# A change to a kernel

A Trainium2 kernel in Tile. Each change is traced through the code before it is run; then its result is given, and at the end why.

## The inputs

From the reference program:

~~~python
D_MODEL = 1024
BATCH = 1
SEQ = 256
DEPTH = 2
EPS = 1e-6
HEAD_DIM = 64
ATTN_Q_HEADS = 8
ATTN_KV_HEADS = 2
ATTN_GROUP = ATTN_Q_HEADS // ATTN_KV_HEADS
ATTN_WIDTH = ATTN_Q_HEADS * HEAD_DIM
KV_WIDTH = ATTN_KV_HEADS * HEAD_DIM
WINDOW = 128
ATTN_BLOCK = WINDOW
ROPE_THETA = 10000.0
SSM_HEADS = 8
SSM_HEAD_DIM = 64
SSM_WIDTH = SSM_HEADS * SSM_HEAD_DIM
SSM_GROUPS = 2
SSM_HEADS_PER_GROUP = SSM_HEADS // SSM_GROUPS
SSM_STATE = 128
CONV_WIDTH = 4
CONV_CH = SSM_WIDTH + 2 * SSM_GROUPS * SSM_STATE
CHUNK = 128
MIX_WIDTH = ATTN_WIDTH + SSM_WIDTH
IN_WIDTH = ATTN_WIDTH + 2 * KV_WIDTH + SSM_WIDTH + CONV_CH + SSM_HEADS
IN_SPLITS = [ATTN_WIDTH,
             ATTN_WIDTH + KV_WIDTH,
             ATTN_WIDTH + 2 * KV_WIDTH,
             ATTN_WIDTH + 2 * KV_WIDTH + SSM_WIDTH,
             ATTN_WIDTH + 2 * KV_WIDTH + SSM_WIDTH + CONV_CH]
FFN_DIM = 2816
N_EXPERTS = 8
TOP_K = 2
EXPERT_DIM = 3584
MOE_BLOCK = 256
N_DENSE = (DEPTH + 1) // 2
~~~

The reference program's inputs, by name, type and shape:

~~~text
x: float32 [1, 256, 1024]
c: float32 [1, 1024]
positions: int32 [1, 256]
ada_w: float32 [2, 1024, 6144]
ada_b: float32 [2, 6144]
norm_mix_g: float32 [2, 1024]
norm_ffn_g: float32 [2, 1024]
w_in: float32 [2, 1024, 2312]
w_out: float32 [2, 1024, 1024]
attn_sinks: float32 [2, 8]
conv_w: float32 [2, 4, 1024]
conv_b: float32 [2, 1024]
dt_bias: float32 [2, 8]
a_log: float32 [2, 8]
d_skip: float32 [2, 8]
ssm_norm_g: float32 [2, 512]
ffn_w_gate: float32 [1, 1024, 2816]
ffn_w_up: float32 [1, 1024, 2816]
ffn_w_down: float32 [1, 2816, 1024]
router_w: float32 [1, 1024, 8]
moe_w_gate: float32 [1, 8, 1024, 3584]
moe_w_up: float32 [1, 8, 1024, 3584]
moe_w_down: float32 [1, 8, 3584, 1024]
final_norm_g: float32 [1024]
~~~

## The kernel

This version passes the check below. Parts that the changes do not touch are left out, as marked.

~~~python
import numpy as np
from contextlib import ExitStack
import concourse.bass as bass
import concourse.tile as tile
from concourse import mybir
F32 = mybir.dt.float32
F32R = mybir.dt.float32r
I32 = mybir.dt.int32
U32 = mybir.dt.uint32
AF = mybir.ActivationFunctionType
OP = mybir.AluOpType
AX = mybir.AxisListType
P = 128
D = 1024
KT = D // P
T = 256
# ... lines 17 to 20 left out
NE = 8
# ... lines 22 to 24 left out
RAW = 2080
# ... lines 26 to 29 left out
def two_pi_parts():
    left = 2.0 * np.pi
    parts = []
# ... lines 33 to 40 left out
class Weight:
    def __init__(self, parts, nk, width):
        self.parts, self.half, self.width = parts, nk // 2, width
# ... lines 44 to 47 left out
    def hi(self, k, a=0, b=None):
        return self._at(0, k)[:, a:b]
    def lo(self, k, a=0, b=None):
        return self._at(1, k)[:, a:b]
class Stream:
    def __init__(self, nc, raw_pool, split_pool, units):
        self.nc, self.raw_pool, self.split_pool, self.units = nc, raw_pool, split_pool, units
        self.loaded = 0
        self.consumed = 0
        self.done = [False] * len(units)
        self.tiles = {}
        self.parts = {}
        self.next = 0
        self.split_to = 0
        self.split_unit = None
        self.split_half = 0
        self.split_count = 0
        self.used_count = 0
    def pump(self):
        while self.consumed < len(self.units) and self.done[self.consumed]:
            self.consumed += 1
        while self.loaded < len(self.units) and self.loaded < self.consumed + RAW_BUFS:
            u = self.units[self.loaded]
            t = self.raw_pool.tile([P, RAW], F32, name="raw")
            for a, b, src in u["loads"]:
                n = len(src.shape) - 1
                dst = t[:, a:b]
                if n == 2:
                    dst = dst.rearrange("p (k f) -> p k f", k=src.shape[1])
# ... lines 77 to 79 left out
    def _split(self):
# ... lines 81 to 92 left out
        hi = self.split_pool.tile([P, RAW // 2], F32R, name="hi")
        lo = self.split_pool.tile([P, RAW // 2], F32R, name="lo")
# ... lines 95 to 111 left out
        while j not in self.parts or len(self.parts[j]) < 2:
# ... lines 113 to 126 left out
def trunk(ctx, tc, x, c, positions, ada_w, ada_b, norm_mix_g, norm_ffn_g, w_in, w_out, attn_sinks,
# ... lines 128 to 130 left out
    V, A, G, PE = nc.vector, nc.scalar, nc.gpsimd, nc.tensor
    const = ctx.enter_context(tc.tile_pool(name="const", bufs=1))
    raw_pool = ctx.enter_context(tc.tile_pool(name="raws", bufs=RAW_BUFS))
    split_pool = ctx.enter_context(tc.tile_pool(name="splits", bufs=SPLIT_BUFS))
    act = ctx.enter_context(tc.tile_pool(name="act", bufs=1))
    psum = ctx.enter_context(tc.tile_pool(name="psum", bufs=1, space=bass.MemoryType.PSUM))
    def ps(tag):
        return psum.tile([P, 512], F32, name="ps_" + tag, tag=tag, bufs={"w": 3, "m": 3, "d": 1, "a": 1}[tag])
    def bcast_rows(src, n, off=0):
# ... lines 140 to 142 left out
        units.append(dict(kind="w", tag=tag, loads=loads, n=n))
    def add_cols(tag, w2d, c0, width):
        for kh in range(2):
            src = w2d[kh * 512:(kh + 1) * 512, c0:c0 + width].rearrange("(k p) f -> p k f", p=P)
            add_w(tag, [(0, 4 * width, src)], 4 * width)
    def add_rows(tag, w2d, r0, nrow):
        src = w2d[r0:r0 + nrow * P, :].rearrange("(k p) f -> p k f", p=P)
        add_w(tag, [(0, nrow * D, src)], nrow * D)
    def add_ada(l, g, k):
        units.append(dict(kind="raw", tag=("ada", l, g, k), n=2048,
                          loads=[(0, 2048, ada_w[l, k * P:(k + 1) * P, g * 2048:(g + 1) * 2048])]))
    WIN = [("bc", 1792, 520), ("x", 1280, 512), ("q", 0, 512), ("kv", 512, 256), ("z0", 768, 256), ("z1", 1024, 256)]
    def win_units(l):
        out_ = []
        for tag, c0, width in WIN:
            if width == 256:
                src = w_in[l, :, c0:c0 + width].rearrange("(k p) f -> p k f", p=P)
                out_.append(lambda s=src, t=tag: add_w((t, l), [(0, 8 * 256, s)], 8 * 256))
            else:
                for kh in range(2):
                    src = w_in[l, kh * 512:(kh + 1) * 512, c0:c0 + width].rearrange("(k p) f -> p k f", p=P)
                    out_.append(lambda s=src, t=tag, w=width: add_w((t, l), [(0, 4 * w, s)], 4 * w))
        return out_
    FCH = [(i * 512, min(512, FFN - i * 512)) for i in range((FFN + 511) // 512)]
    def ffn_units():
        out_ = []
        for ci, (c0, w) in enumerate(FCH):
            for half in range(0, w, 256):
                for wt, tag in ((ffn_w_gate[0], "g"), (ffn_w_up[0], "u")):
                    src = wt[:, c0 + half:c0 + half + 256].rearrange("(k p) f -> p k f", p=P)
                    out_.append(lambda s=src, t=tag: add_w((t, "ffn"), [(0, 2048, s)], 2048))
                src = ffn_w_down[0, c0 + half:c0 + half + 256, :].rearrange("(k p) f -> p k f", p=P)
                out_.append(lambda s=src: add_w(("d", "ffn"), [(0, 2048, s)], 2048))
        return out_
    def add_ada_half(l, part, k2):
        src = ada_w[l, k2 * 2 * P:(k2 + 1) * 2 * P, 4096 + part * D:4096 + (part + 1) * D].rearrange("(k p) f -> p k f", p=P)
        units.append(dict(kind="raw", tag=("adah", l, part, k2), n=2048, loads=[(0, 2048, src)]))
# ... lines 180 to 183 left out
    for k in range(KT):
# ... lines 185 to 187 left out
    for k in range(KT):
        add_ada(0, 1, k)
    for k2 in range(4):
        add_ada_half(0, 0, k2)
    wo_units(0)
    for k2 in range(4):
        add_ada_half(0, 1, k2)
    n_ffn = 3 * FFN // 256
    n_late = 3 * KT
    ada_at = [(i + 1) * n_late // n_ffn - i * n_late // n_ffn for i in range(n_ffn)]
    n = 0
    for i, f in enumerate(ffn_units()):
        f()
        for _ in range(ada_at[i]):
            add_ada(1, n // KT, n % KT)
            n += 1
    for f in win_units(1):
        f()
    wo_units(1)
    def add_down(e, ch):
        for hf in range(2):
# ... lines 209 to 214 stand in the diff
            if pend_d is not None:
                add_down(*pend_d)
            pend_d = (e, ch)
    add_down(*pend_d)
    S = Stream(nc, raw_pool, split_pool, units)
    xtok = act.tile([P, 2, D], F32, name="xtok", tag="A8")
    for b in range(2):
        nc.sync.dma_start(xtok[:, b, :], x[0, b * P:(b + 1) * P, :])
    rows1 = act.tile([P, P], F32, name="rows1", tag="sq", bufs=3)
    rows2 = act.tile([P, P], F32, name="rows2", tag="sq", bufs=3)
    o = 0
    col = {}
    for nm, t, n in (("nmg", norm_mix_g, 16), ("nfg", norm_ffn_g, 16), ("ng", ssm_norm_g, 8),
                     ("cb", conv_b, 16), ("cw", conv_w, 64), ("fg", final_norm_g, 8)):
        src = bass.AP(tensor=t.tensor, offset=t.offset, ap=[[P, n], [1, P]])
        nc.scalar.dma_start(rows1[o:o + n, :], src)
# ... lines 231 to 235 left out
    small = const.tile([P, 4, DEPTH * 8], F32)
# ... lines 237 to 239 left out
    pos_i = const.tile([P, 2], I32)
    nc.scalar.dma_start(pos_i, bass.AP(tensor=positions.tensor, offset=positions.offset, ap=[[1, P], [P, 2]]))
    ifr = const.tile([P, 32], F32)
    nc.scalar.dma_start(ifr, bcast_rows(inv_freq, 32))
    rw = const.tile([P, KT, NE], F32)
    nc.scalar.dma_start(rw, router_w[0].rearrange("(k p) e -> p k e", p=P))
    jp = const.tile([P, P], F32)
    G.iota(jp, pattern=[[1, P]], base=0, channel_multiplier=-1, allow_small_or_imprecise_dtypes=True)
    iota_t = const.tile([P, T], F32)
    G.iota(iota_t, pattern=[[1, T]], base=0, channel_multiplier=0, allow_small_or_imprecise_dtypes=True)
    ident = const.tile([P, P], F32)
    V.tensor_scalar(ident, jp, 0.0, None, op0=OP.is_equal)
    tri = const.tile([P, P], F32)
    V.tensor_scalar(tri, jp, 0.0, None, op0=OP.is_ge)
    before = const.tile([P, P], F32)
    V.tensor_scalar(before, jp, 0.0, None, op0=OP.is_gt)
    BF = mybir.dt.bfloat16
    amask2 = const.tile([P, 2, T], BF)
    amask4 = const.tile([P, 4, P], BF)
    dmask4 = const.tile([P, 4, P], BF)
    identb = const.tile([P, P], BF)
# ... lines 261 to 267 left out
    ones = const.tile([P, P], F32)
    V.memset(ones, 1.0)
    sel4 = const.tile([P, 1], F32)
    V.memset(sel4, 1.0 / 32.0)
    tok1 = const.tile([P, 2], F32)
    G.iota(tok1, pattern=[[P, 2]], base=1, channel_multiplier=1, allow_small_or_imprecise_dtypes=True)
    vt = const.tile([P, P], F32)
    p = ps("w")
    PE.transpose(p[:, 0:P], rows1, ident)
    PE.transpose(p[:, P:P + 104], rows2[0:104, :], ident[0:104, 0:104])
    V.tensor_copy(vt, p[:, 0:P])
    adab = const.tile([P, 96], F32)
    V.tensor_copy(adab, p[:, P + 8:P + 104])
    aneg = const.tile([P, DEPTH * 8], F32)
    A.activation(aneg, alog_bc, AF.Exp)
    V.tensor_scalar(aneg, aneg, -1.0, None, op0=OP.mult)
    ct = const.tile([P, KT], F32)
    A.activation(ct, p[:, P:P + 8], AF.Silu)
    xT = const.tile([P, KT, T], F32)
    for b in range(2):
        for h in range(2):
            p = ps("w")
            for k in range(4):
                PE.transpose(p[:, k * P:(k + 1) * P], xtok[:, b, (4 * h + k) * P:(4 * h + k + 1) * P], ident)
            V.tensor_copy(xT[:, 4 * h:4 * h + 4, b * P:(b + 1) * P], p.rearrange("p (k t) -> p k t", k=4))
    cs2 = const.tile([P, 2, 2, 64], F32)
    posf = const.tile([P, 2], F32)
# ... lines 295 to 299 left out
    for w_ in range(2):
# ... lines 301 to 303 left out
        V.tensor_scalar(kk, ang, 1.0 / (2.0 * np.pi), quarter, op0=OP.mult, op1=OP.add)
        V.tensor_scalar(kk, kk, MAGIC, -MAGIC, op0=OP.add, op1=OP.add)
        r = act.tile([P, 2, 32], F32, name="rr", tag="t1c")
        V.scalar_tensor_tensor(r, kk, -tp[0], ang, op0=OP.mult, op1=OP.add)
        for part in tp[1:]:
            V.scalar_tensor_tensor(r, kk, -part, r, op0=OP.mult, op1=OP.add)
        lim = 3.1415925
        V.tensor_scalar(r, r, quarter * 2.0 * np.pi, lim, op0=OP.add, op1=OP.min)
        V.tensor_scalar(r, r, -lim, None, op0=OP.max)
        if w_ == 0:
            A.activation(cs2[:, 0, :, 0:32], r, AF.Sin)
            V.tensor_copy(cs2[:, 0, :, 32:64], cs2[:, 0, :, 0:32])
# ... lines 316 to 325 stand in the diff
        j, t = S.take_raw(("ada", l, g, k))
        if k == 0:
            ada_ps[0] = ps("a")
        p = ada_ps[0]
        for i in range(4):
            PE.matmul(p[32 * i:32 * i + 32, :], ct[:, k:k + 1].to_broadcast([P, 32]), t[:, i * 512:(i + 1) * 512],
                      start=(k == 0), stop=(k == KT - 1))
        S.release(j)
        if k == KT - 1:
            ada_out(l, g, p)
    ada_acc = {}
    def ada_late(l, g, k):
        j, t = S.take_raw(("ada", l, g, k))
        if k == 0:
            ada_acc[g] = act.tile([P, 2048], F32, name="adacc", tag=("A8", "B8", "xbc")[g])
# ... lines 341 to 344 left out
        if k == KT - 1:
# ... lines 346 to 349 left out
    def ada_out(l, g, p):
        r = act.tile([P, 512], F32, name="adar", tag="adar")
        A.activation(r, p, AF.Copy)
        p2 = ps("a")
        for i in range(4):
            PE.transpose(p2[:, i * P:(i + 1) * P], r[:, i * P:(i + 1) * P], ident)
# ... lines 356 to 358 left out
    def ada_half(l, part, k2):
        j, t = S.take_raw(("adah", l, part, k2))
        if k2 == 0:
            ada_ps[0] = ps("a")
        p = ada_ps[0]
        for k in range(2):
            kk = k2 * 2 + k
            for i in range(2):
                q = k * 2 + i
                PE.matmul(p[32 * q:32 * q + 32, :], ct[:, kk:kk + 1].to_broadcast([P, 32]),
                          t[:, k * D + i * 512:k * D + (i + 1) * 512], start=(k2 == 0), stop=(k2 == 3))
        S.release(j)
        if k2 == 3:
# ... lines 372 to 378 left out
            dst = modT[l][:, o0:o0 + 8].rearrange("p (c j) -> p c j", c=2)
            V.tensor_tensor(dst, pv[:, 0:2, :], adab[:, l * 48 + o0:l * 48 + o0 + 8].rearrange("p (c j) -> p c j", c=2), op=OP.add)
            V.tensor_tensor(dst, pv[:, 2:4, :], dst, op=OP.add)
    def mod(l, i):
        return modT[l][:, i * 8:(i + 1) * 8]
# ... lines 384 to 399 left out
    class Norm:
        def __init__(self):
            self.p = None
        def add(self, k):
            if self.p is None:
                self.p = ps("m")
            sq = act.tile([P, T], F32, name="sq", tag="sq", bufs=3)
            A.activation(sq, xT[:, k, :], AF.Square)
            i = k % 4
            PE.matmul(self.p[32 * i:32 * i + 32, 0:T], ones[:, 0:32], sq, start=(k < 4), stop=(k >= 4))
        def rstd(self):
            part = act.tile([P, T], F32, name="npart", tag="kT")
            A.activation(part, self.p[:, 0:T], AF.Copy)
            p2 = ps("m")
            for b in range(2):
                PE.matmul(p2[:, b:b + 1], part[:, b * P:(b + 1) * P], sel4, start=True, stop=True)
            return rsqrt(p2[:, 0:2], 1.0 / D, 2, "n")
        def rstd_bc(self):
            y = self.rstd()
            p3 = ps("m")
            for b in range(2):
                PE.matmul(p3[:, b * P:(b + 1) * P], y[:, b:b + 1].to_broadcast([P, P]), ident, start=True, stop=True)
            return p3[:, 0:T]
    def make_amp(l, which):
        amp = act.tile([P, KT], F32, name="amp", tag="amp", bufs=2)
# ... lines 425 to 431 stand in the diff
        sh = mod(l, 3 * which)
        for k in range(KT):
# ... lines 434 to 441 stand in the diff
        PE.matmul(o_, s_hi, m_hi, start=start, stop=False, skip_group_check=True)
        PE.matmul(o_, s_hi, m_lo, start=False, stop=False, skip_group_check=True)
        PE.matmul(o_, s_lo, m_hi, start=False, stop=stop, skip_group_check=True)
    chains = []
    def spawn(gen):
        chains.append([gen, 0])
    def tick(n=1):
        for _ in range(n):
            for ch in list(chains):
                if ch[1] > 0:
                    ch[1] -= 1
                    continue
# ... lines 454 to 458 left out
    def drain():
        while chains:
            tick()
    def feat_tile(l, h, tag, width, extra):
        hi, lo = h
        b0, b1 = ps("w"), ps("w")
        bx = ps("m") if extra else None
        for kh in range(2):
            w = S.take((tag, l), 4)
            for hf in range(2):
                if extra:
                    for k in (2 * hf, 2 * hf + 1):
                        kk_ = kh * 4 + k
                        mm3(bx[0:8, 0:T], w.hi(k, 512, 520), w.lo(k, 512, 520), hi[:, kk_, :], lo[:, kk_, :],
                            kk_ == 0, kk_ == KT - 1)
                for i in range(4):
                    b = (b0, b1)[i // 2][:, (i % 2) * T:(i % 2 + 1) * T]
                    for k in (2 * hf, 2 * hf + 1):
                        kk_ = kh * 4 + k
                        mm3(b, w.hi(k, i * P, (i + 1) * P), w.lo(k, i * P, (i + 1) * P), hi[:, kk_, :], lo[:, kk_, :],
                            kk_ == 0 and i % 2 == 0, kk_ == KT - 1)
# ... lines 480 to 484 left out
    def tok_tile(l, h, tag, width):
        hi, lo = h
        bs = [ps("w"), ps("w")]
        nk = 2048 // width
        for kh in range(KT // nk):
            w = S.take((tag, l), nk)
            for hf in range(2):
                for b in range(2):
                    for k in range(hf * nk // 2, (hf + 1) * nk // 2):
                        kk_ = kh * nk + k
# ... lines 495 to 505 left out
    def mixer(l, h):
        xbc = act.tile([P, 8, T], F32, name="xbc", tag="xbc")
# ... lines 508 to 526 left out
        hp = act.tile([P, 512], F32, name="hp", tag="hp")
        dt = dv[:, 5, :]
        def rope(src, nh, b, dst):
# ... lines 530 to 539 left out
            if nh == 8:
                dv_, a_, b_ = (t.rearrange(f, g=2, d=64) for t, f in ((dst, "p (i g d) -> p g i d"),
# ... lines 542 to 547 left out
        def k_chain(bs):
# ... lines 549 to 556 left out
            late["kT"] = act.tile([P, T], F32, name="kT", tag="kT")
            A.activation(late["kT"], p[:, 0:T], AF.Copy)
            ready.add("k")
        def attn_unit(n, g, hf):
            kT = late["kT"]
            nk = T if n else P
            nh = 2 if n else 4
            sm = act.tile([P, 512], F32, name="sm", tag="sm", bufs=4)
# ... lines 565 to 567 left out
            PE.matmul(bk, identb, (amask2 if n else amask4).rearrange("p a b -> p (a b)"), start=True, stop=False,
                      skip_group_check=True)
# ... lines 570 to 575 left out
            mx, es, rs, rd = (st[:, i_, 0:nh] for i_ in range(4))
# ... lines 577 to 592 left out
            p_ = ps("m")
# ... lines 594 to 638 left out
        def conv(b0, b1, base):
            for i in range(4):
                src = (b0, b1)[i // 2][:, (i % 2) * T:(i % 2 + 1) * T]
# ... lines 642 to 711 left out
        def decay(ch, g):
            bc = ps("m")
            PE.matmul(bc, identb, dmask4.rearrange("p a b -> p (a b)"), start=True, stop=False, skip_group_check=True)
            for h4 in range(4):
                hh = ch * 8 + g * 4 + h4
                PE.matmul(bc[:, h4 * P:(h4 + 1) * P], dta[:, hh:hh + 1].to_broadcast([P, P]), tri, start=False, stop=True,
                          skip_group_check=True)
# ... lines 719 to 721 left out
            for h4 in range(4):
                hh = ch * 8 + g * 4 + h4
# ... lines 724 to 773 left out
        def ssm_out(g):
# ... lines 775 to 787 left out
            p_ = ps("m")
            for i in range(2):
                for ch in range(2):
                    o_ = i * T + ch * P
                    PE.transpose(p_[:, o_:o_ + P], yg[:, ch, i * P:(i + 1) * P], ident)
# ... lines 793 to 795 left out
            for i in range(2):
                m_ = 4 + g * 2 + i
                gcol = vt[:, col["ng"] + l * 4 + g * 2 + i:][:, 0:1]
                A.activation(mhi[:, m_, :], p_[:, i * T:(i + 1) * T], AF.Copy, scale=gcol)
                V.scalar_tensor_tensor(mlo[:, m_, :], p_[:, i * T:(i + 1) * T], gcol, mhi[:, m_, :].bitcast(F32),
                                       op0=OP.mult, op1=OP.subtract)
# ... lines 802 to 806 left out
        spawn(k_chain(tok_tile(l, h, "kv", 256)))
        for g in range(2):
            spawn(ssm_out(g))
            spawn(mix_chain(g))
        for g in range(2):
            bz = tok_tile(l, h, f"z{g}", 256)
            for b in range(2):
                A.activation(zs[:, b, g * 256:(g + 1) * 256], bz[b][:, 0:256], AF.Silu)
            ready.add(("z", g))
        mhi = act.tile([P, KT, T], F32R, name="mx_hi", tag="act_hi")
        mlo = act.tile([P, KT, T], F32R, name="mx_lo", tag="act_lo")
# ... lines 818 to 830 stand in the diff
                for m_ in range(8):
                    b = banks[m_ // 2][:, (m_ % 2) * T:(m_ % 2 + 1) * T]
                    mm3(b, w.hi(k, m_ * P, (m_ + 1) * P), w.lo(k, m_ * P, (m_ + 1) * P), mhi[:, kk_, :], mlo[:, kk_, :],
                        n == 0 and k == 0 and m_ % 2 == 0, last)
# ... lines 835 to 840 stand in the diff
                tick()
        assert not chains
    def ffn(h, fill):
        hi, lo = h
        fill = list(fill)
        dn = [ps("w"), ps("w"), ps("w"), ps("d")]
        nh = FFN // 256
        count = [0]
        def filler():
            count[0] += 1
            for _ in range(ada_at[count[0] - 1]):
                fill.pop(0)()
        def proj(tag, i):
            b = ps("m")
            w = S.take((tag, "ffn"), 8)
            for hf in range(2):
                for m_ in range(2):
                    for k in range(4 * hf, 4 * hf + 4):
                        mm3(b[:, m_ * T:(m_ + 1) * T], w.hi(k, m_ * P, (m_ + 1) * P), w.lo(k, m_ * P, (m_ + 1) * P),
                            hi[:, k, :], lo[:, k, :], k == 0 and m_ == 0, k == KT - 1)
                S.used()
            filler()
            return b
        def down(i, hh, hl):
            w = S.take(("d", "ffn"), 2)
            for k in range(2):
                for m_ in range(8):
                    mm3(dn[m_ // 2][:, (m_ % 2) * T:(m_ % 2 + 1) * T], w.hi(k, m_ * P, (m_ + 1) * P),
                        w.lo(k, m_ * P, (m_ + 1) * P), hh[:, k, :], hl[:, k, :],
                        i == 0 and k == 0 and m_ % 2 == 0, i == nh - 1 and k == 1)
                S.used()
            filler()
        for i in range(nh):
            g = proj("g", i)
            u = proj("u", i)
            sg = act.tile([P, 512], F32, name="sg", tag="rm", bufs=2)
            A.activation(sg, g, AF.Silu)
            V.tensor_tensor(sg, sg, u, op=OP.mult)
            hh = act.tile([P, 2, T], F32R, name="hh", tag="mt", bufs=2)
            hl = act.tile([P, 2, T], F32R, name="hl", tag="pt", bufs=2)
            sgv = sg.rearrange("p (a b) -> p a b", a=2)
            A.activation(hh, sgv, AF.Copy)
            V.tensor_tensor(hl, sgv, hh.bitcast(F32), op=OP.subtract)
            down(i, hh, hl)
        assert not fill
        return dn
    def overflow(cnt_i, slot, gfull, htok_h, htok_l):
        ecol = act.tile([P, 1], F32, name="ecol", tag="ecol")
        V.memset(ecol, 0.0)
        cnt = nc.values_load(cnt_i[0:1, 0:1], min_val=0, max_val=T)
        with tc.If(cnt > CAP):
            with tc.For_i(0, NE, 1) as e:
                overflow_expert(e, ecol, slot, gfull, htok_h, htok_l)
    def overflow_expert(e, ecol, slot, gfull, htok_h, htok_l):
# ... lines 895 to 899 left out
        oh = act.tile([P, 2, P], F32, name="ooh", tag="kr")
# ... lines 901 to 906 left out
        V.tensor_scalar(ecol, ecol, 1.0, None, op0=OP.add)
        p_ = ps("m")
        for b in range(2):
            PE.matmul(p_[:, 0:2], oh[:, b, :], mvo[:, b, :], start=(b == 0), stop=(b == 1))
        info = act.tile([P, 2], F32, name="oinfo", tag="oinfo")
        V.tensor_copy(info, p_[:, 0:2])
        xg = act.tile([P, KT, P], F32, name="oxg", tag="act_hi")
        for k in range(KT):
            p_ = ps("m")
            n = 0
            for src in (htok_h, htok_l):
                for b in range(2):
                    PE.matmul(p_[:, 0:P], src[:, b, k * P:(k + 1) * P].bitcast(F32), oh[:, b, :], start=(n == 0), stop=(n == 3))
                    n += 1
            V.tensor_copy(xg[:, k, :], p_[:, 0:P])
        def load(w, r0, c0):
            t = act.tile([P, 512], F32, name="ow", tag="rm", bufs=2)
# ... lines 924 to 926 left out
        for ch in range(7):
            gu = []
            for w in (moe_w_gate, moe_w_up):
                b = ps("w")
                for k in range(KT):
                    PE.matmul(b, xg[:, k, :], load(w, k * P, ch * 512), start=(k == 0), stop=(k == KT - 1))
                gu.append(b)
            sg = act.tile([P, 512], F32, name="osg", tag="mt", bufs=2)
            A.activation(sg, gu[0], AF.Silu)
            V.tensor_tensor(sg, sg, gu[1], op=OP.mult)
            p_ = ps("m")
            for j in range(4):
                PE.transpose(p_[:, j * P:(j + 1) * P], sg[:, j * P:(j + 1) * P], ident)
            ht = act.tile([P, 512], F32, name="oht_", tag="pt", bufs=2)
            V.tensor_copy(ht, p_)
            for j in range(4):
                for n in range(2):
                    PE.matmul(y[n], ht[:, j * P:(j + 1) * P], load(moe_w_down, ch * 512 + j * P, n * 512),
                              start=(ch == 0 and j == 0), stop=(ch == 6 and j == 3))
        ys = []
        for n in range(2):
            ys.append(act.tile([P, 512], F32, name="oys", tag="qr", bufs=2))
            V.tensor_scalar(ys[n], y[n], info[:, 1:2], None, op0=OP.mult)
        oht = act.tile([P, T], F32, name="ooht", tag="kT")
        V.tensor_scalar(info[:, 0:1], info[:, 0:1], -1.0, None, op0=OP.add)
        V.tensor_scalar(oht, iota_t, info[:, 0:1], None, op0=OP.is_equal)
        for m_ in range(KT):
# ... lines 954 to 1066 stand in the diff
            for j in range(4):
                PE.transpose(p_[:, j * P:(j + 1) * P], sg[:, j * P:(j + 1) * P], ident)
            hh = act.tile([P, 4, P], F32R, name="hh", tag="mt", bufs=2)
            hl = act.tile([P, 4, P], F32R, name="hl", tag="pt", bufs=2)
            pv = p_.rearrange("p (j s) -> p j s", j=4)
            A.activation(hh, pv, AF.Copy)
            V.tensor_tensor(hl, pv, hh.bitcast(F32), op=OP.subtract)
            return hh, hl
        def down(e, ch, y, hh, hl):
            for hf in range(2):
                w = S.take(("d", e), 2)
                for k in range(2):
                    for n_ in range(2):
                        j = hf * 2 + k
                        mm3(y[n_], hh[:, j, :], hl[:, j, :], w.hi(k, n_ * 512, (n_ + 1) * 512),
                            w.lo(k, n_ * 512, (n_ + 1) * 512), ch == 0 and j == 0, ch == 6 and j == 3)
                    S.used()
        def combine(e, y):
            gcol = inf[:, e, 1:2]
            yh, yl = [], []
            for n_ in range(2):
                yh.append(act.tile([P, 512], F32R, name="yh", tag="sm", bufs=4))
                yl.append(act.tile([P, 512], F32R, name="yl", tag="sm", bufs=4))
                A.activation(yh[n_], y[n_], AF.Copy, scale=gcol)
                V.scalar_tensor_tensor(yl[n_], y[n_], gcol, yh[n_].bitcast(F32), op0=OP.mult, op1=OP.subtract)
            oht = act.tile([P, T], F32R, name="oht", tag="kr")
            idx = act.tile([P, 1], F32, name="idx", tag="idx")
            V.tensor_scalar(idx, inf[:, e, 0:1], -1.0, None, op0=OP.add)
            V.tensor_scalar(oht, iota_t, idx, None, op0=OP.is_equal)
            def piece(m2):
                p_ = ps("m")
                for k in range(2):
                    m_ = m2 * 2 + k
                    c0 = m_ % 4 * P
                    PE.matmul(p_[:, k * T:(k + 1) * T], yh[m_ // 4][:, c0:c0 + P], oht, start=True, stop=False)
                    PE.matmul(p_[:, k * T:(k + 1) * T], yl[m_ // 4][:, c0:c0 + P], oht, start=False, stop=True)
                for k in range(2):
                    m_ = m2 * 2 + k
# ... lines 1105 to 1124 stand in the diff
                V.tensor_tensor(sg, sg, u, op=OP.mult)
                if prev is not None:
                    _, pe_, pch, py = prev
                    down(pe_, pch, py, hh, hl)
                    if pch == 6:
# ... lines 1130 to 1137 stand in the diff
        hh, hl = transp(prev[0])
        down(prev[1], prev[2], prev[3], hh, hl)
        return combine(prev[1], prev[3])
    norm = Norm()
    for k in range(KT):
        norm.add(k)
    for k in range(KT):
        ada_step(0, 0, k)
    amp = make_amp(0, 0)
    h = modulate(norm, 0, 0, amp)
    m = mixer(0, h)
    for k in range(KT):
        ada_step(0, 1, k)
        tick()
    for k2 in range(4):
        ada_half(0, 0, k2)
        tick()
    norm = Norm()
    out_proj(0, m, norm)
    amp = make_amp(0, 1)
    h = modulate(norm, 0, 1, amp)
    for k2 in range(4):
        ada_half(0, 1, k2)
    dn = ffn(h, [lambda n=n: ada_late(1, n // KT, n % KT) for n in range(n_late)])
    norm = Norm()
    for m_ in range(8):
        V.scalar_tensor_tensor(xT[:, m_, :], dn[m_ // 2][:, (m_ % 2) * T:(m_ % 2 + 1) * T], mod(0, 5)[:, m_:m_ + 1],
                               xT[:, m_, :], op0=OP.mult, op1=OP.add)
        norm.add(m_)
    amp = make_amp(1, 0)
# ... lines 1168 to 1178 stand in the diff
        norm.add(2 * m2)
        norm.add(2 * m2 + 1)
    fgb = act.tile([P, D], F32, name="fgb", tag="B8")
    nc.scalar.dma_start(fgb, bcast_rows(final_norm_g, D))
    rt = norm.rstd()
    ot = act.tile([P, 2, D], F32, name="ot", tag="A8")
    for b in range(2):
        for hf in range(2):
            p_ = ps("w")
            for k in range(4):
                PE.transpose(p_[:, k * P:(k + 1) * P], xT[:, hf * 4 + k, b * P:(b + 1) * P], ident)
            sl = slice(hf * 512, (hf + 1) * 512)
            V.scalar_tensor_tensor(ot[:, b, sl], p_, rt[:, b:b + 1], fgb[:, sl], op0=OP.mult, op1=OP.mult)
            nc.sync.dma_start(out[0, b * P:(b + 1) * P, sl], ot[:, b, sl])
# ... lines 1193 to 1197 left out
def kernel(**inputs):
# ... lines 1199 to 1202 left out
    for name in _INS:
        a = np.ascontiguousarray(inputs[name])
        arrays["in_" + name] = a
        args.append(nc.dram_tensor("in_" + name, a.shape, mybir.dt.from_np(a.dtype), kind="ExternalInput").ap())
    f = inv_freq_table()
    arrays["in_inv_freq"] = f
    args.append(nc.dram_tensor("in_inv_freq", f.shape, mybir.dt.from_np(f.dtype), kind="ExternalInput").ap())
    args.append(nc.dram_tensor("out_0", (1, T, D), F32, kind="ExternalOutput").ap())
# ... lines 1211 to 1214 left out
~~~

## The check

Each version is built for the chip and then run in the instruction-level simulator with its race detector on. The run must end, and the outputs must be finite and agree with the reference within bounds. A version can fail by a data race, a semaphore race, a deadlock, NaN or inf, wrong values, a read of memory that it has not written, or a refusal by the build. The simulator fills memory that was never written with NaN and refuses most reads of bytes that still belong to an earlier tile. Tile gives a tile its slot at its first write; tiles of one tag take their slots in the order in which the code first writes them, while other ready work may be reordered; a deadlock over slots is found when the kernel is built. The race detector takes semaphore waits and drains, with what follows from them, as order. Queue order serves between TensorE's matmuls and transposes, except in the row-tile case below; on another engine it does not order a compute instruction's write after an earlier compute instruction's read, whatever the distance. It also counts as data races, when nothing orders them, two engines on one PSUM bank and 32-partition quadrant, reads included; two matmuls from different row tiles of one tiling mode into one bank and quadrant; and two Pool instructions in which different Q7 cores both read or both write the same 16 partitions, the cores being counted from each operand's start partition. A wait on an engine's compute instruction covers its earlier compute instructions. Most reads of SBUF or PSUM bytes last written under another tensor's name are refused, padding included.

## Change 1, to the kernel above

~~~diff
--- before.py
+++ after.py
@@ -209,6 +209,9 @@
             add_rows(("d", e), moe_w_down[0, e], ch * 512 + hf * 256, 2)
     pend_d = None
     for e in range(NE):
+        if e == 4:
+            add_down(*pend_d)
+            pend_d = None
         for ch in range(7):
             for wt, tag in ((moe_w_gate, "g"), (moe_w_up, "u")):
                 add_cols((tag, e), wt[0, e], ch * 512, 512)
@@ -316,10 +319,6 @@
         else:
             A.activation(cs2[:, 1, :, 32:64], r, AF.Sin)
             V.tensor_scalar(cs2[:, 1, :, 0:32], cs2[:, 1, :, 32:64], -1.0, None, op0=OP.mult)
-    rwh = const.tile([P, KT, NE], F32R)
-    rwl = const.tile([P, KT, NE], F32R)
-    A.activation(rwh, rw, AF.Copy)
-    V.tensor_tensor(rwl, rw, rwh.bitcast(F32), op=OP.subtract)
     modT = [const.tile([P, 48], F32, name=f"modT{l}") for l in range(DEPTH)]
     ada_ps = {}
     def ada_step(l, g, k):
@@ -425,7 +424,7 @@
         g = vt[:, col["nmg" if which == 0 else "nfg"] + l * 8:][:, 0:8]
         V.scalar_tensor_tensor(amp, mod(l, 3 * which + 1), 1.0, g, op0=OP.add, op1=OP.mult)
         return amp
-    def modulate(norm, l, which, amp, full=None):
+    def modulate(norm, l, which, amp):
         r = norm.rstd_bc()
         hi = act.tile([P, KT, T], F32R, name="act_hi", tag="act_hi")
         lo = act.tile([P, KT, T], F32R, name="act_lo", tag="act_lo")
@@ -434,8 +433,6 @@
             t = act.tile([P, T], F32, name="nt", tag="sq", bufs=3)
             V.scalar_tensor_tensor(t, xT[:, k, :], amp[:, k:k + 1], r, op0=OP.mult, op1=OP.mult)
             A.activation(hi[:, k, :], t, AF.Identity, bias=sh[:, k:k + 1])
-            if full is not None:
-                V.tensor_scalar(full[:, k, :], t, sh[:, k:k + 1], None, op0=OP.add)
             V.scalar_tensor_tensor(lo[:, k, :], t, sh[:, k:k + 1], hi[:, k, :].bitcast(F32), op0=OP.add, op1=OP.subtract)
         return hi, lo
     def mm3(o_, s_hi, s_lo, m_hi, m_lo, start, stop):
@@ -818,13 +815,15 @@
         mixed.extend((mhi, mlo))
         ready.add("win")
         return mhi, mlo, ready
-    def out_proj(l, m, norm):
+    def out_proj(l, m, norm, route=None):
         mhi, mlo, ready = m
         banks = [ps("w"), ps("w"), ps("w"), ps("d")]
         for n, kp in enumerate(WO_ORDER):
             while (("mix", kp) if kp < 2 else ("ssm", kp - 2)) not in ready:
                 tick()
             w = S.take(("wo", l), 2)
+            if n == 3 and route:
+                route.prepare()
             for k in range(2):
                 kk_ = 2 * kp + k
                 last = n == 3 and k == 1
@@ -835,6 +834,8 @@
                     if last:
                         V.scalar_tensor_tensor(xT[:, m_, :], b, mod(l, 2)[:, m_:m_ + 1], xT[:, m_, :], op0=OP.mult, op1=OP.add)
                         norm.add(m_)
+                        if route:
+                            route.add(m_)
                     if m_ == 3:
                         tick()
                 S.used()
@@ -954,113 +955,144 @@
             p_ = ps("m")
             PE.matmul(p_[:, 0:T], ys[m_ // 4][:, m_ % 4 * P:(m_ % 4 + 1) * P], oht, start=True, stop=True)
             V.scalar_tensor_tensor(xT[:, m_, :], p_[:, 0:T], mod(1, 5)[:, m_:m_ + 1], xT[:, m_, :], op0=OP.mult, op1=OP.add)
-    def moe(h, hfull):
-        hi, lo = h
-        lg = ps("m")
-        n = 0
-        for k in range(KT):
-            for a_, b_ in ((rwh, hi), (rwh, lo), (rwl, hi), (rwl, lo)):
-                PE.matmul(lg[0:8, 0:T], a_[:, k, :], b_[:, k, :], start=(n == 0), stop=(n == 4 * KT - 1))
-                n += 1
-        lgs = act.tile([8, T], F32, name="lgs", tag="kT")
-        V.tensor_copy(lgs, lg[0:8, 0:T])
-        lt = ps("m")
-        for b in range(2):
-            PE.transpose(lt[:, b * 8:(b + 1) * 8], lgs[:, b * P:(b + 1) * P], ident[0:8, 0:8])
+    class Route:
+        def __init__(self, amp, norm):
+            self.amp, self.norm = amp, norm
+        def prepare(self):
+            amp, sh = self.amp, mod(1, 3)
+            xr = act.tile([P, 2, KT, P], F32, name="xr", tag="xbc")
+            self.diag, self.shb = xr[:, 0], xr[:, 1].rearrange("p k f -> p (k f)")
+            V.tensor_tensor(self.diag, ident[:, None, :].to_broadcast([P, KT, P]), amp[:, :, None].to_broadcast([P, KT, P]),
+                            op=OP.mult)
+            self.rwa = act.tile([P, KT, NE], F32, name="rwa", tag="rwa")
+            V.tensor_tensor(self.rwa, rw, amp[:, :, None].to_broadcast([P, KT, NE]), op=OP.mult)
+            self.lb = act.tile([P, NE], F32, name="lb", tag="lb")
+            self.mv = act.tile([P, 2, NE, 2], F32, name="mv", tag="mv")
+            V.tensor_copy(self.mv[:, :, :, 0], tok1[:, :, None].to_broadcast([P, 2, NE]))
+            lb_ps = ps("a")
+            for k in range(KT):
+                PE.matmul(lb_ps[:, 0:NE], sh[:, k:k + 1].to_broadcast([P, P]), rw[:, k, :], start=(k == 0), stop=(k == KT - 1))
+            V.tensor_copy(self.lb, lb_ps[:, 0:NE])
+            for hf in range(2):
+                p_ = ps("m")
+                for k in range(4):
+                    kk_ = hf * 4 + k
+                    PE.matmul(p_[:, k * P:(k + 1) * P], sh[:, kk_:kk_ + 1].to_broadcast([P, P]), ident, start=True, stop=True)
+                A.activation(self.shb[:, hf * 512:(hf + 1) * 512], p_, AF.Copy)
+            self.lg = ps("a")
+            self.xp = []
+        def add(self, k):
+            for b in range(2):
+                PE.matmul(self.lg[:, b * NE:(b + 1) * NE], xT[:, k, b * P:(b + 1) * P], self.rwa[:, k, :],
+                          start=(k == 0 and b == 0), stop=(k == KT - 1), skip_group_check=True)
+            if k % 4 == 3:
+                hf = k // 4
+                for b in range(2):
+                    p_ = ps("d" if hf and b else "w")
+                    for j in range(4):
+                        PE.matmul(p_[:, j * P:(j + 1) * P], xT[:, hf * 4 + j, b * P:(b + 1) * P], self.diag[:, hf * 4 + j, :],
+                                  start=True, stop=True)
+                    self.xp.append((hf, b, p_))
+    def moe(route):
+        r = route.norm.rstd()
         lo8 = act.tile([P, 2, NE], F32, name="lo8", tag="lo8")
-        V.tensor_copy(lo8, lt[:, 0:16].rearrange("p (b e) -> p b e", b=2))
+        mx = act.tile([P, 2, 8], F32, name="mx8", tag="mx8")
+        ix = act.tile([P, 2, 8], U32, name="ix8", tag="ix8")
+        fx = act.tile([P, 2, 2], F32, name="fx", tag="fx")
+        gg = act.tile([P, 2, 2], F32, name="gg", tag="gg")
+        dd = act.tile([P, 3, 2], F32, name="dd", tag="dd")
+        oh8 = act.tile([P, 2, 2, NE], F32, name="oh8", tag="oh8")
+        og8 = act.tile([P, 2, 2, NE], F32, name="og8", tag="og8")
         gfull = act.tile([P, 2, NE], F32, name="gfull", tag="gfull")
         msk = act.tile([P, 2, NE], F32, name="msk", tag="msk")
         slot = act.tile([P, 2, NE], F32, name="slot", tag="slot")
         for b in range(2):
-            mx = act.tile([P, 8], F32, name="mx8", tag="mx8", bufs=2)
-            ix = act.tile([P, 8], U32, name="ix8", tag="ix8", bufs=2)
-            fx = act.tile([P, 2], F32, name="fx", tag="fx", bufs=2)
-            gg = act.tile([P, 4], F32, name="gg", tag="gg", bufs=2)
-            oh = act.tile([P, 2, NE], F32, name="oh8", tag="oh8", bufs=2)
-            V.max(mx, lo8[:, b, :])
-            V.max_index(ix, mx, lo8[:, b, :])
-            V.tensor_copy(fx, ix[:, 0:2])
-            V.tensor_tensor(gg[:, 0:1], mx[:, 1:2], mx[:, 0:1], op=OP.subtract)
-            A.activation(gg[:, 1:2], gg[:, 0:1], AF.Exp)
-            V.tensor_scalar(gg[:, 0:1], gg[:, 1:2], 1.0, None, op0=OP.add)
-            V.reciprocal(gg[:, 2:3], gg[:, 0:1])
-            V.tensor_tensor(gg[:, 3:4], gg[:, 1:2], gg[:, 2:3], op=OP.mult)
-            for j in range(2):
-                V.tensor_scalar(oh[:, j, :], iota_t[:, 0:NE], fx[:, j:j + 1], None, op0=OP.is_equal)
-            V.tensor_tensor(msk[:, b, :], oh[:, 0, :], oh[:, 1, :], op=OP.add)
-            V.tensor_scalar(gfull[:, b, :], oh[:, 0, :], gg[:, 2:3], None, op0=OP.mult)
-            V.scalar_tensor_tensor(gfull[:, b, :], oh[:, 1, :], gg[:, 3:4], gfull[:, b, :], op0=OP.mult, op1=OP.add)
+            V.scalar_tensor_tensor(lo8[:, b, :], route.lg[:, b * NE:(b + 1) * NE], r[:, b:b + 1], route.lb, op0=OP.mult, op1=OP.add)
+        for b in range(2):
+            V.max(mx[:, b, :], lo8[:, b, :])
+        for b in range(2):
+            V.max_index(ix[:, b, :], mx[:, b, :], lo8[:, b, :])
+        V.tensor_copy(fx, ix[:, :, 0:2])
+        V.tensor_tensor(oh8, iota_t[:, None, None, 0:NE].to_broadcast([P, 2, 2, NE]), fx[:, :, :, None].to_broadcast([P, 2, 2, NE]),
+                        op=OP.is_equal)
+        V.tensor_tensor(msk, oh8[:, :, 0, :], oh8[:, :, 1, :], op=OP.add)
         pp = ps("m")
         PE.matmul(pp[:, 0:8], before, msk[:, 0, :], start=True, stop=True)
         PE.matmul(pp[:, 8:16], before, msk[:, 1, :], start=True, stop=False)
         PE.matmul(pp[:, 8:16], ones, msk[:, 0, :], start=False, stop=True)
         PE.matmul(pp[:, 16:24], ones, msk[:, 0, :], start=True, stop=False)
         PE.matmul(pp[:, 16:24], ones, msk[:, 1, :], start=False, stop=True)
+        V.tensor_tensor(slot, pp[:, 0:16].rearrange("p (b e) -> p b e", b=2), msk, op=OP.mult)
+        V.scalar_tensor_tensor(slot, msk, -1.0, slot, op0=OP.add, op1=OP.add)
+        htok_h = act.tile([P, 2, D], F32R, name="htok_h", tag="A8")
+        htok_l = act.tile([P, 2, D], F32R, name="htok_l", tag="B8")
+        for hf, b, p_ in route.xp:
+            sl = slice(hf * 512, (hf + 1) * 512)
+            t = act.tile([P, 512], F32, name="ht", tag="sm", bufs=4)
+            V.scalar_tensor_tensor(t, p_, r[:, b:b + 1], route.shb[:, sl], op0=OP.mult, op1=OP.add)
+            A.activation(htok_h[:, b, sl], t, AF.Copy)
+            V.tensor_tensor(htok_l[:, b, sl], t, htok_h[:, b, sl].bitcast(F32), op=OP.subtract)
+        V.tensor_tensor(dd[:, 0, :], mx[:, :, 1], mx[:, :, 0], op=OP.subtract)
+        A.activation(dd[:, 1, :], dd[:, 0, :], AF.Exp)
+        V.tensor_scalar(dd[:, 0, :], dd[:, 1, :], 1.0, None, op0=OP.add)
+        V.reciprocal(gg[:, :, 0], dd[:, 0, :])
+        V.tensor_tensor(gg[:, :, 1], dd[:, 1, :], gg[:, :, 0], op=OP.mult)
+        V.tensor_tensor(og8, oh8, gg[:, :, :, None].to_broadcast([P, 2, 2, NE]), op=OP.mult)
+        V.tensor_tensor(gfull, og8[:, :, 0, :], og8[:, :, 1, :], op=OP.add)
+        mv = route.mv
+        V.tensor_copy(mv[:, :, :, 1], gfull)
         cmax = act.tile([P, 1], F32, name="cmax", tag="cmax")
         V.tensor_reduce(cmax, pp[:, 16:24], axis=AX.X, op=OP.max)
         cnt_i = act.tile([P, 1], I32, name="cnt_i", tag="cnt_i")
         V.tensor_copy(cnt_i, cmax)
-        V.tensor_tensor(slot, pp[:, 0:16].rearrange("p (b e) -> p b e", b=2), msk, op=OP.mult)
-        V.scalar_tensor_tensor(slot, msk, -1.0, slot, op0=OP.add, op1=OP.add)
-        htok_h = act.tile([P, 2, D], F32R, name="htok_h", tag="A8")
-        htok_l = act.tile([P, 2, D], F32R, name="htok_l", tag="B8")
-        for b in range(2):
-            for hf in range(2):
-                p_ = ps("w")
-                for k in range(4):
-                    PE.transpose(p_[:, k * P:(k + 1) * P], hfull[:, hf * 4 + k, b * P:(b + 1) * P], ident)
-                sl = slice(hf * 512, (hf + 1) * 512)
-                A.activation(htok_h[:, b, sl], p_, AF.Copy)
-                V.tensor_tensor(htok_l[:, b, sl], p_, htok_h[:, b, sl].bitcast(F32), op=OP.subtract)
         inf = act.tile([P, NE, 2], F32, name="inf", tag="inf")
-        mv = act.tile([P, 2, NE, 2], F32, name="mv", tag="mv")
-        for b in range(2):
-            V.tensor_copy(mv[:, b, :, 1], gfull[:, b, :])
-            V.tensor_scalar(mv[:, b, :, 0], gfull[:, b, :], 0.0, tok1[:, b:b + 1], op0=OP.mult, op1=OP.add)
         def onehot(e):
             oh = act.tile([P, 2, 2, P], F32R, name="oh", tag="hp")
-            for b in range(2):
-                for q in range(2):
+            for q in range(2):
+                for b in range(2):
                     V.tensor_scalar(oh[:, b, q, :], iota_t[:, 0:P], slot[:, b, e + q:e + q + 1], None, op0=OP.is_equal)
+            return oh
+        def info(e, oh):
             p_ = ps("m")
             for q in range(2):
                 for b in range(2):
                     PE.matmul(p_[:, q * 2:q * 2 + 2], oh[:, b, q, :].bitcast(F32), mv[:, b, e + q, :],
                               start=(b == 0), stop=(b == 1))
             V.tensor_copy(inf[:, e:e + 2, :], p_[:, 0:4].rearrange("p (q c) -> p q c", q=2))
-            return oh
-        xgh = act.tile([P, KT, 2, P], F32R, name="act_hi", tag="act_hi")
-        xgl = act.tile([P, KT, 2, P], F32R, name="act_lo", tag="act_lo")
-        def gather(oh):
-            n_ = 0
-            for src, dst in ((htok_h, xgh), (htok_l, xgl)):
-                for k2 in range(4):
-                    p_ = ps("m")
-                    for k in range(2):
-                        f = k2 * 2 + k
-                        for b in range(2):
-                            PE.matmul(p_[:, k * T:(k + 1) * T], src[:, b, f * P:(f + 1) * P],
-                                      oh[:, b].rearrange("p q s -> p (q s)"), start=(b == 0), stop=(b == 1))
-                    d_ = dst[:, k2 * 2:k2 * 2 + 2].rearrange("p k q s -> p (k q s)")
-                    if n_ % 2:
-                        V.tensor_copy(d_, p_)
-                    else:
-                        A.activation(d_, p_, AF.Copy)
-                    n_ += 1
+        xg = []
+        def gather_part(oh, k2):
+            for src, dst in ((htok_h, xg[0]), (htok_l, xg[1])):
+                p_ = ps("m")
+                for k in range(2):
+                    f = k2 * 2 + k
+                    for b in range(2):
+                        PE.matmul(p_[:, k * T:(k + 1) * T], src[:, b, f * P:(f + 1) * P],
+                                  oh[:, b].rearrange("p q s -> p (q s)"), start=(b == 0), stop=(b == 1))
+                d_ = dst[:, k2 * 2:k2 * 2 + 2].rearrange("p k q s -> p (k q s)")
+                if dst is xg[1]:
+                    V.tensor_copy(d_, p_)
+                else:
+                    A.activation(d_, p_, AF.Copy)
+        def gather(e, oh):
+            return [lambda k2=k2: gather_part(oh, k2) for k2 in range(4)] + [lambda: info(e, oh)]
         pend = []
         def step_pend():
             if pend:
                 pend.pop(0)()
-        def proj(tag, e, b):
+        def proj(tag, e, b, parts=()):
             q = e % 2
+            parts = list(parts)
             for kh in range(2):
                 w = S.take((tag, e), 4)
                 for k in range(4):
                     kk_ = kh * 4 + k
-                    mm3(b, xgh[:, kk_, q, :], xgl[:, kk_, q, :], w.hi(k), w.lo(k), kk_ == 0, kk_ == KT - 1)
+                    if parts and k % 2 == 0:
+                        parts.pop(0)()
+                    mm3(b, xg[0][:, kk_, q, :], xg[1][:, kk_, q, :], w.hi(k), w.lo(k), kk_ == 0, kk_ == KT - 1)
                     if k % 2:
                         S.used()
+            while parts:
+                parts.pop(0)()
             step_pend()
         def transp(sg):
             p_ = ps("m")
@@ -1105,20 +1137,32 @@
                     V.scalar_tensor_tensor(xT[:, m_, :], p_[:, k * T:(k + 1) * T], mod(1, 5)[:, m_:m_ + 1], xT[:, m_, :],
                                            op0=OP.mult, op1=OP.add)
             return [lambda m2=m2: piece(m2) for m2 in range(4)]
-        overflow(cnt_i, slot, gfull, htok_h, htok_l)
-        oh = onehot(0)
-        gather(oh)
         prev = None
         y = None
         for e in range(NE):
+            parts = ()
+            if e == 4:
+                while pend:
+                    step_pend()
+                hh, hl = transp(prev[0])
+                down(prev[1], prev[2], prev[3], hh, hl)
+                for f in combine(prev[1], prev[3]):
+                    f()
+                prev = None
+                overflow(cnt_i, slot, gfull, htok_h, htok_l)
+            if e in (0, 4):
+                xg[:] = [act.tile([P, KT, 2, P], F32R, name=t, tag=t) for t in ("act_hi", "act_lo")]
+                parts = gather(e, onehot(e))
             for ch in range(7):
                 g = ps("w")
-                proj("g", e, g)
+                proj("g", e, g, parts)
+                parts = ()
                 if prev is not None:
                     hh, hl = transp(prev[0])
                 u = ps("w")
                 proj("u", e, u)
-                if e % 2 and ch == 6 and e + 1 < NE:
+                ahead = ch == 6 and e in (1, 5)
+                if ahead:
                     oh = onehot(e + 1)
                 sg = act.tile([P, 512], F32, name="sg", tag="rm", bufs=2)
                 A.activation(sg, g, AF.Silu)
@@ -1130,8 +1174,9 @@
                         pend.extend(combine(pe_, py))
                 if ch == 0:
                     y = (ps("d"), ps("a"))
-                if e % 2 and ch == 6 and e + 1 < NE:
-                    gather(oh)
+                if ahead:
+                    for f in gather(e + 1, oh):
+                        f()
                 prev = (sg, e, ch, y)
         while pend:
             step_pend()
@@ -1168,11 +1213,9 @@
     h = modulate(norm, 1, 0, amp)
     m = mixer(1, h)
     norm = Norm()
-    out_proj(1, m, norm)
-    amp = make_amp(1, 1)
-    hfull = act.tile([P, KT, T], F32, name="hfull", tag="xbc")
-    h = modulate(norm, 1, 1, amp, full=hfull)
-    last = moe(h, hfull)
+    route = Route(make_amp(1, 1), norm)
+    out_proj(1, m, norm, route)
+    last = moe(route)
     norm = Norm()
     for m2, f in enumerate(last):
         f()
~~~

### Trace

1. The diff, in order.
 - Unit list: at e == 4 the pending `add_down` (3,6) is emitted early and `pend_d` cleared.
 - `rwh`, `rwl` and `hfull` go; `modulate` loses `full`.
 - `out_proj` takes `route`; `prepare()` runs at n == 3 and `add(m_)` after each xT update.
 - `Route`: SBUF tags "xbc", "rwa", "lb", "mv"; PSUM "a" twice, "m" twice, then three "w" and one "d".
 - `moe(route)`: logits from `route.lg`, batched top-2, `htok` from `route.xp`.
 - `gather` becomes a list of parts, run inside `proj` at e 0 and 4; `xg` is allocated at e 0 and 4.
 - `overflow` moves to e == 4, behind a flush of expert 3.
 - The caller builds `Route(make_amp(1, 1), norm)` before `out_proj`.

2. Does the stream order match consumption? Units for e=3, ch=6 are g, u, down(3,5); then at e=4 comes down(3,6), then g and u of (4,0) with no down, since `pend_d` is None. The code at e=3, ch=6 takes g, u and down(3,5); at e=4 it runs `down(prev[1], ...)` = (3,6), sets `prev = None`, takes g and u of (4,0), and skips `down`. For (4,1) both sides have g, u, down(4,0). The final down(7,6) follows the loops on both. The sequences agree.

3. PSUM in `out_proj`. `banks` hold all three "w" slots and "d". In the last pass at m_=3 the updates of m_=0..3 have been written, so banks[0] and banks[1] have no later reader; `add(3)` with hf=0 takes two "w", exactly those slots. At m_=7, hf=1: b=0 takes "w" (banks[2], last read at m_=5) and b=1 takes "d" (banks[3], last read by the update of m_=7 just before `route.add(7)`). Each slot's last reader precedes its new writer in code, and that reader needs only matmuls already ahead on TensorE. No cycle.

4. Slot "a": `lb_ps` is read by `V.tensor_copy(self.lb, ...)` before `lg` is first written, and `lg` lives until the lo8 lines. The next "a" is y at e=0, ch=0, after that. Could a leftover chain want "a" or "xbc" while `route` holds them? Reaching n == 3 requires passing the ready test for all four kp, so both mix and both ssm results are complete. The chain endings are partly left out, but their products are already marked ready and `assert not chains` still stands.

5. Slots "m": `prepare` takes two, each evacuated by ScalarE; `norm.p` holds one from m_=0 to `rstd`, which takes a second; `pp` is read by `slot` and `cmax`. Never more than three needed together.

6. Written-bits of `lg`. `start=(k == 0 and b == 0)`: the first matmul clears bits over the whole bank on all four quadrants and writes columns 0..7. For k=0, b=1 columns 8..15 have clear bits, so it overwrites; k=1..7 add to both. The Trainium skill's PSUM page states this idiom for two groups with disjoint columns in one bank. The four column slices in `xp` and `shb` each use start=True with a single matmul, so clearing bits loses nothing.

7. Arithmetic. lhsT is xT[:, k, tokens], [feature, token]; with `diag` the output is x[t,f]·amp[f]. Times `r[:, b:b+1]` plus `shb` = mod(1,3) in every row gives the modulated value. Logits: sum of x·amp·rw, times r, plus the sum of sh·rw in `lb`; algebraically equal to the old logits. `rstd()` has tokens on partitions, as `y[:, b:b+1]` in `rstd_bc` and the final `rt` show. All operands are F32, so the removed hi/lo split is not missed.

8. Who writes what is read? `xr` is [P,2,8,128], 8192 B per partition, equal to `xbc` at 8·256·4. The diag half is written whole; `shb` columns 0..511 and 512..1023 by hf 0 and 1. `mv[...,0]` comes from tok1 in `prepare`, `mv[...,1]` from gfull in `moe`, both ahead of `info`. `dd[:, 2]` is never written and never read. `og8`, `oh8`, `gg` are full. New tags total 256+32+24+128 bytes or little more, against 512 freed in `const`.

9. Operand rules. `lo8` and `t` take one PSUM tensor each, the rest in SBUF. `oh8` uses three free dimensions on `tensor_tensor`, as rope's "p g i d" operands do, and the Trainium skill's DVE operand page gives that instruction three 3-D patterns. A stride-0 stationary operand also stands in `rstd_bc`'s `y[:, b:b+1].to_broadcast([P, P])`. GpSimd gets no new work.

10. Top-2 values. `gg[:, :, 0]` = 1/(1+exp(m1−m0)) and `gg[:, :, 1]` = exp·that; `og8[p,b,j,e]` is one-hot j times gate j; summing over j gives the old gfull. `slot` is unchanged.

11. Are gathered blocks ready when `proj` reads them? At e=0, ch=0: kh=0,k=0 pops part 0 (f=0,1) before kk=0,1; k=2 pops part 1 (f=2,3); kh=1 pops parts 2 and 3 before kk=4,5 and 6,7; `info` is popped in the trailing loop. Both experts' columns q=0,1 are filled, so e=1 needs none. At e=1, ch=6 the gather for (2,3) comes after the u projection, the last reader of the old blocks. e=4 gathers (4,5), e=5 gathers (6,7). Every index e+q stays within 0..7. `k2=k2` binds each lambda, and `oh` is a parameter.

12. The "hp" tag has one slot: `onehot(2)` is first written after the parts of expert 0 are issued; likewise 4 and 6. No held reader follows a new writer.

13. The moved overflow. Before it, pend is emptied, expert 3 is carried through `down` and all four pieces, so "sm", "kr", "mt", "pt", "rm", "d" and "a" have no later readers of old tiles. `oxg` takes act_hi after the last read of the first xg; the second xg is allocated only afterwards. `slot`, `gfull`, `htok_h/l`, `cnt_i` remain under their own tags. It adds into xT between expert sums, and experts read htok, not xT. Whether the branch is taken depends on data; its lines are unchanged, and its left-out lines 895 to 926 cannot be checked.

14. "w" and "sm" at entry to `moe`: four `t` tiles use "sm" with bufs=4; each `xp` bank's only reader is the `t` line, so `g = ps("w")` finds the first freed. TensorE's `pp` matmuls wait on msk only, which depends on lg and r, not on a "w" slot.

15. Weighing. The riskiest new access is `xp` taking "w" and "d" while `banks` are still in use; the updates of m_=0..3 and 4..7 written ahead of each `add` close it. Next are `lg`'s shared bank, closed by the single start, and the reordered down(3,6), closed by step 2. No fault found; the forecast is a pass, with residual doubt over left-out chain and overflow lines.

Verdict before the run: it passes the check (chance of passing: 85 in 100).

### Result

The version passed the check.

## Why change 1 passed

A near version deadlocked:

~~~text
DeadlockException: Deadlock detected!
Tile fgb_14931 (needed by I-14932, InstDMACopy from kernel.py::1225) is waiting for a slot of tag 'B8' of pool 'act' (bufs=1); all of that tag's slots are held by htok_l_5441.
Tile oh_12615 (needed by I-12616, InstTensorScalarPtr from kernel.py::1053) is waiting for a slot of tag 'hp' of pool 'act' (bufs=1); all of that tag's slots are held by oh_10568.
Tile hi_10614 (needed by I-10616, InstActivation from kernel.py::95) is waiting for a slot of tag 'hi' (without tag= or offset=, a tile's tag is its name) of pool 'splits' (bufs=5); all of that tag's slots are held by hi_10592, hi_9769, hi_9779, hi_9791, hi_9801.
[cut]
~~~

From that version to this one:

~~~diff
--- before.py
+++ after.py
@@ -1060,8 +1060,7 @@
                               start=(b == 0), stop=(b == 1))
             V.tensor_copy(inf[:, e:e + 2, :], p_[:, 0:4].rearrange("p (q c) -> p q c", q=2))
-        xgh = act.tile([P, KT, 2, P], F32R, name="act_hi", tag="act_hi")
-        xgl = act.tile([P, KT, 2, P], F32R, name="act_lo", tag="act_lo")
+        xg = []
         def gather_part(oh, k2):
-            for src, dst in ((htok_h, xgh), (htok_l, xgl)):
+            for src, dst in ((htok_h, xg[0]), (htok_l, xg[1])):
                 p_ = ps("m")
                 for k in range(2):
@@ -1071,5 +1070,5 @@
                                   oh[:, b].rearrange("p q s -> p (q s)"), start=(b == 0), stop=(b == 1))
                 d_ = dst[:, k2 * 2:k2 * 2 + 2].rearrange("p k q s -> p (k q s)")
-                if dst is xgl:
+                if dst is xg[1]:
                     V.tensor_copy(d_, p_)
                 else:
@@ -1090,5 +1089,5 @@
                     if parts and k % 2 == 0:
                         parts.pop(0)()
-                    mm3(b, xgh[:, kk_, q, :], xgl[:, kk_, q, :], w.hi(k), w.lo(k), kk_ == 0, kk_ == KT - 1)
+                    mm3(b, xg[0][:, kk_, q, :], xg[1][:, kk_, q, :], w.hi(k), w.lo(k), kk_ == 0, kk_ == KT - 1)
                     if k % 2:
                         S.used()
@@ -1153,4 +1152,5 @@
                 overflow(cnt_i, slot, gfull, htok_h, htok_l)
             if e in (0, 4):
+                xg[:] = [act.tile([P, KT, 2, P], F32R, name=t, tag=t) for t in ("act_hi", "act_lo")]
                 parts = gather(e, onehot(e))
             for ch in range(7):
~~~

The easiest place to break was `overflow(cnt_i, slot, gfull, htok_h, htok_l)`, now between experts 3 and 4. Its `xg` ("oxg") uses tag "act_hi" of a pool with bufs=1. The near version kept one `xgh` on that tag through all eight experts: gathered before the overflow, written and read again after it. Its slot could not be released before expert 7, yet "oxg" needs it at e == 4, and the later gathers come behind that block.

The passing line is `xg[:] = [act.tile([P, KT, 2, P], F32R, name=t, tag=t) for t in ("act_hi", "act_lo")]` under `if e in (0, 4)`. The first tile's last read is expert 3's u projection; "oxg" follows, then a second tile.

The message is cut and prints no wait on "act_hi". Its lines likely show the stalled tail: `oh_12615` wants "hp" from `oh_10568`, which fits expert 4's one-hot with stalled gathers; `hi_10614` lacks a split slot; `fgb_14931` waits for "B8", held by `htok_l_5441`. The difference between the versions is only the lifetime of this tile and of its "act_lo" twin. In the kernel before the change, the overflow ran before any gather, so "oxg" was finished before the gather tiles' first write. The rule, slots given at first write and in code order per tag, comes from the check's text.

On a chip. No chip run of this version is shown, and a pass in the simulator leaves that open.

The trace in hindsight. Step 13 decided it: "oxg takes act_hi after the last read of the first xg; the second xg is allocated only afterwards", which is what the near version lacked. Step 15 nevertheless ranked `xp` and `lg` as the riskiest and left this tile out.

Step 13 is also false in "its left-out lines 895 to 926 cannot be checked": the gaps there are 895 to 899, 901 to 906 and 924 to 926, and the "oxg" tile with its fill is printed.

Recounted and holding: 8192 bytes for `xr`, 512 freed, the two "w", then "w" and "d" banks, the five gather parts.

Steps 4, 9 and 13 leaned on left-out chain, rope and overflow lines. The pass settles the slot order and the build's acceptance of `oh8`; whether the overflow branch ran is not shown.

To carry over. When a block that borrows a single-buffered tag moves into the middle of a loop, check that no tile of that tag is used both before and after it; here a fresh tile after the block ends the old one's lifetime.
